# A change to a kernel

A Trainium2 kernel in Tile for eight cores. Each change is traced through the code before it is run; then its result is given, and at the end why.

## The inputs

From the reference program:

~~~python
D_MODEL = 1024
BATCH = 1
SEQ = 256
DEPTH = 1
CHUNK = 64
RNN_WIDTH = 1024
RNN_BLOCKS = 16
RNN_BLOCK_DIM = RNN_WIDTH // RNN_BLOCKS
CONV_WIDTH = 4
LRU_C = 8.0
FOX_HEADS = 16
FOX_HEAD_DIM = 64
FOX_WIDTH = FOX_HEADS * FOX_HEAD_DIM
QUERY_BLOCK = 128
N_BRANCHES = 2
IN_COLS = 2 * RNN_WIDTH + 3 * FOX_WIDTH + FOX_HEADS + N_BRANCHES * D_MODEL
N_EXPERTS = 32
TOP_K = 4
D_FF = 1024
SWIGLU_LIMIT = 7.0
SWIGLU_ALPHA = 1.702
RMS_EPS = 1e-6
kernel_name = "hybrid_rglru_fox_moe_block"
_drawn_inputs = setup_float32
def setup_float32(seed: int = 0) -> dict:
    key = jax.random.key(0)
    ks = jax.random.split(key, 24)
    f32 = jnp.float32
    nrm = lambda k, shape, scale: jax.random.normal(k, shape, f32) * scale
    u = jax.random.uniform(ks[9], (RNN_WIDTH,), f32, 0.9, 0.999)
    sig_l = u ** (1.0 / LRU_C)
    lru_lambda = jnp.log(sig_l) - jnp.log1p(-sig_l)
    return {
        "x": nrm(ks[0], (BATCH, SEQ, D_MODEL), 1.0),
        "g_mix": 1.0 + nrm(ks[1], (D_MODEL,), 0.02),
        "w_in": nrm(ks[2], (D_MODEL, IN_COLS), D_MODEL ** -0.5),
        "conv_w": nrm(ks[3], (CONV_WIDTH, RNN_WIDTH), CONV_WIDTH ** -0.5),
        "conv_b": nrm(ks[4], (RNN_WIDTH,), 0.01),
        "w_rg": nrm(ks[5], (RNN_BLOCKS, RNN_BLOCK_DIM, RNN_BLOCK_DIM), RNN_BLOCK_DIM ** -0.5),
        "b_rg": nrm(ks[6], (RNN_WIDTH,), 0.01),
        "w_ig": nrm(ks[7], (RNN_BLOCKS, RNN_BLOCK_DIM, RNN_BLOCK_DIM), RNN_BLOCK_DIM ** -0.5),
        "b_ig": nrm(ks[8], (RNN_WIDTH,), 0.01),
        "lru_lambda": lru_lambda,
        "b_f": 2.0 + nrm(ks[10], (FOX_HEADS,), 0.1),
        "w_lru_out": nrm(ks[11], (RNN_WIDTH, D_MODEL), RNN_WIDTH ** -0.5),
        "w_fox_out": nrm(ks[12], (FOX_WIDTH, D_MODEL), FOX_WIDTH ** -0.5),
        "w_o": nrm(ks[13], (D_MODEL, D_MODEL), D_MODEL ** -0.5),
        "g_ffn": 1.0 + nrm(ks[14], (D_MODEL,), 0.02),
        "w_router": nrm(ks[15], (D_MODEL, N_EXPERTS), D_MODEL ** -0.5),
        "b_router": nrm(ks[16], (N_EXPERTS,), 0.01),
        "w_gate_up": nrm(ks[17], (N_EXPERTS, D_MODEL, 2 * D_FF), D_MODEL ** -0.5),
        "b_gate_up": nrm(ks[18], (N_EXPERTS, 2 * D_FF), 0.01),
        "w_down": nrm(ks[19], (N_EXPERTS, D_FF, D_MODEL), D_FF ** -0.5),
        "b_down": nrm(ks[20], (N_EXPERTS, D_MODEL), 0.01),
        "g_final": 1.0 + nrm(ks[21], (D_MODEL,), 0.02),
    }
def setup_float32(seed=0):
    import zlib
    import numpy as np
    out = dict(_drawn_inputs(seed))
    spreads = {}
    factors = {'b_rg': 26.616, 'b_ig': 25.74, 'b_gate_up': 8.0, 'b_down': 8.0, 'g_final': 20.972}
    for name, (base, spread) in spreads.items():
        noise = np.random.default_rng([zlib.crc32(name.encode()), seed]).standard_normal(out[name].shape)
        drawn = base * np.exp(spread * noise) if base else spread * noise
        out[name] = __import__('jax').numpy.asarray(drawn.astype(out[name].dtype))
    for name, factor in factors.items():
        out[name] = (out[name] * factor).astype(out[name].dtype)
    return out
def setup_inputs():
    return {k: jnp.asarray(v).astype(jnp.bfloat16) for k, v in setup_float32(0).items()}
~~~

## The kernel

This version passes the check below. Lines that stand in the diff are not repeated here, as marked.

~~~python
import numpy as np
import ml_dtypes
import concourse.bass as bass
import concourse.tile as tile
from concourse import mybir
_N_CORES = 8
_ALL = ("core_a", "core_b", "hbm")
# ... lines 8 to 17 stand in the diff
        "conv_w": (None, _ALL),
        "conv_b": (_ALL,),
        "w_rg": (_ALL, None, None),
        "b_rg": (_ALL,),
        "w_ig": (_ALL, None, None),
        "b_ig": (_ALL,),
        "lru_lambda": (_ALL,),
        "b_f": (_ALL,),
        "w_lru_out": (None, _ALL),
        "w_fox_out": (None, _ALL),
        "w_o": (_ALL, None),
        "w_gate_up": (_ALL, None, None),
        "b_gate_up": (_ALL, None),
        "w_down": (_ALL, None, None),
# ... lines 32 to 52 stand in the diff
    groups = [list(range(_N_CORES))]
# ... lines 54 to 71 stand in the diff
            sems=7,
        ) as cc:
# ... lines 74 to 211 stand in the diff
    V.tensor_scalar(sp4, sp, 4.0, None, ALU.mult)
# ... lines 213 to 240 stand in the diff
    pk = proj("k")
    V.tensor_copy(kT[:], pk[:])
    plx = proj("lx")
    xpad = sb.tile([128, 260], F32, name="xpad")
    V.memset(xpad[:, 0:4], 0.0)
    S.copy(xpad[:, 4:260], plx[:])
    xc = sb.tile([128, 256], F32, name="xc")
# ... lines 248 to 255 stand in the diff
    thr = sb.tile([128, 256], F32, name="thr", tag="s1")
    thi = sb.tile([128, 256], F32, name="thi", tag="s2")
    S.activation(thr[:], pg[:, 0, :], ACT.Tanh, bias=hbr, scale=0.5)
    S.activation(thi[:], pg[:, 1, :], ACT.Tanh, bias=hbi, scale=0.5)
    av = sb.tile([128, 256], F32, name="av", tag="s3")
    tl = sb.tile([128, 256], F32, name="tl", tag="s4")
    S.activation(av[:], thr[:], ACT.Exp, bias=nsp4, scale=nsp4)
    S.activation(tl[:], thr[:], ACT.Tanh, bias=sp4, scale=sp4)
# ... lines 264 to 269 stand in the diff
    S.copy(zg[:], plg[:])
    S.activation(z2[:], plg[:], ACT.Square)
    V.tensor_scalar(z2[:], z2[:], 0.044715, 1.0, ALU.mult, ALU.add)
# ... lines 273 to 346 stand in the diff
            T.matmul(pAB[:, i, :], w[:, k, :], y[:, k, :], start=(k == 0), stop=(k == 7))
# ... lines 348 to 356 stand in the diff
            T.matmul(pp2[:], mg[:, h * 128:h * 128 + 128], wo[:, n * 512:n * 512 + 512], start=True, stop=True)
            if n:
                S.mul(part[:, h, n * 512:n * 512 + 512], pp2[:], 0.5)
# ... lines 360 to 365 stand in the diff
            for h in range(2):
                T.matmul(b[32 * q:32 * q + 32, :], sel[h], r[:, h, q * 256:q * 256 + 256],
                         start=(h == 0), stop=(h == 1), tile_position=(0, 32 * q))
# ... lines 369 to 392 stand in the diff
            T.matmul(plo[:], xt[:, f, q * 32:q * 32 + 32], wrg[:, q * 2 + f, :],
                     start=(q == 0 and f == 0), stop=(q == 3 and f == 1))
    lg = sb.tile([32, 32], F32, name="lg")
    V.scalar_tensor_tensor(lg[:], plo[:], rs2[0:32, :], brb[:], ALU.mult, ALU.add)
    t8 = sb.tile([32, 8], F32, name="t8")
    V.max(t8[:], lg[:])
    r8 = sb.tile([32, 8], F32, name="r8")
    V.memset(r8[:], -3.0e38)
    V.tensor_copy(r8[:, 0:4], t8[:, 0:4])
    lr = sb.tile([32, 32], F32, name="lr")
    V.match_replace(lr[:], r8[:], lg[:], -3.0e38)
    mk = sb.tile([32, 32], F32, name="mk")
    V.tensor_tensor(mk[:], lr[:], lg[:], ALU.not_equal)
    nm = sb.tile([32, 3], F32, name="nm")
    V.tensor_scalar(nm[:, 0:1], t8[:, 0:1], -1.0, None, ALU.mult)
    e4 = sb.tile([32, 4], F32, name="e4")
    S.activation(e4[:], t8[:, 0:4], ACT.Exp, bias=nm[:, 0:1], accum_out=nm[:, 1:2])
    ew = sb.tile([32, 32], F32, name="ew")
    S.activation(ew[:], lg[:], ACT.Exp, bias=nm[:, 0:1])
    V.reciprocal(nm[:, 2:3], nm[:, 1:2])
    wt = sb.tile([32, 32], F32, name="wt")
    V.scalar_tensor_tensor(wt[:], ew[:], nm[:, 2:3], mk[:], ALU.mult, ALU.mult)
    bcast(Wl[:], wt[:], 4, rearrange="R (h j) (S e) -> S (R j) (h e)", sizes={"h": 2, "e": 4, "S": 8})
# ... lines 416 to 422 stand in the diff
    P = sb.tile([128, 2, 4, CAP], BF, name="P", tag="s4")
# ... lines 424 to 430 stand in the diff
            for h in range(2):
                T.matmul(b[:, f, :], tall[:, d2 * 2 + h, f * 128:f * 128 + 128], P[:, h, :, :],
                         start=(h == 0), stop=(h == 1))
        if d2 % 2:
            S.copy(tg[:, d2 * 2:d2 * 2 + 2, :], b[:])
        else:
            V.tensor_copy(tg[:, d2 * 2:d2 * 2 + 2, :], b[:])
    Pw = sb.tile([128, 2, 4, CAP], BF, name="Pw", tag="s5")
    for h in range(2):
        V.tensor_tensor(Pw[:, h, :, :], P[:, h, :, :],
                        Wl[:, 4 * h:4 * h + 4].unsqueeze(2).broadcast_to([128, 4, CAP]), ALU.mult)
# ... lines 442 to 498 stand in the diff
            b = bank([128, 512], F32, "cmb")
            T.matmul(b[:], WT[:, h, :], bdn[:, ns], start=True, stop=False)
            for pi in range(2):
                T.matmul(b[:], Gm[:, pi, h, :], ys[pi][:, ns], start=False, stop=(pi == 1))
            if n:
# ... lines 504 to 518 stand in the diff
~~~

## The check

Each version is built for the chip and then run in the instruction-level simulator with its race detector on. The run must end, and the outputs must be finite and agree with the reference within bounds. A version can fail by a data race, a semaphore race, a deadlock, NaN or inf, wrong values, a read of memory that it has not written, or a refusal by the build. The simulator fills memory that was never written with NaN and refuses most reads of bytes that still belong to an earlier tile. Tile gives a tile its slot at its first write; tiles of one tag take their slots in the order in which the code first writes them, while other ready work may be reordered; a deadlock over slots is found when the kernel is built.

## Change 1, to the kernel above

~~~diff
--- before.py
+++ after.py
@@ -8,10 +8,12 @@
 ACT = mybir.ActivationFunctionType
 ALU = mybir.AluOpType
 BF = mybir.dt.bfloat16
+FH = mybir.dt.float16
 F32 = mybir.dt.float32
+I32 = mybir.dt.int32
 AX = mybir.AxisListType
 CAP = 64
-NCH = 25
+NCH = 24
 EPS = 1e-6
 def input_shard_spec() -> dict[str, tuple]:
     return {
@@ -32,21 +34,13 @@
         "b_down": (_ALL, None),
     }
 def _constants():
-    c = np.zeros((128, 1152), np.float32)
-    p = np.arange(128)
-    c[:, 0:128] = np.eye(128)
-    c[:, 128:256] = np.where(p[None, :] <= p[:, None], 0.0, -1e30)
-    c[:, 256:384] = p[:, None] < p[None, :]
+    c = np.zeros((9, 128, 64), np.float32)
     for h in range(2):
         for j in range(16):
             for r in range(8):
-                c[r * 16 + j, 384 + 32 * h + h * 16 + j] = 1.0
-    c[:, 448:576] = (p[:, None] % 32) == (p[None, :] % 32)
-    c[:, 576:640] = np.arange(64)[None, :]
-    c[:, 640:768] = 1.0
-    c[0:4, 768:896] = (p[None, :] // 32) == np.arange(4)[:, None]
-    c[0:4, 896:1152] = (np.arange(256)[None, :] // 64) == np.arange(4)[:, None]
-    return c.astype(ml_dtypes.bfloat16)
+                c[0, r * 16 + j, 32 * h + h * 16 + j] = 1.0
+                c[1 + r, r * 16 + j, 32 * h + h * 16 + j] = 1.0
+    return c.reshape(9 * 128, 64).astype(ml_dtypes.bfloat16)
 def kernel(tc: tile.TileContext, ins: dict, outs: list) -> None:
     nc = tc.nc
     out = outs[0]
@@ -54,18 +48,17 @@
     cdram = nc.inline_tensor(_constants(), name="consts")
     with (
         tc.sbuf_pool(name="sb", bufs=1) as sb,
-        tc.sbuf_pool(name="wch", bufs=NCH) as wgu_pool,
+        tc.sbuf_pool(name="wch", bufs=NCH) as wpool,
         tc.sbuf_pool(name="work", bufs=2) as wk,
         tc.psum_pool(name="ps", bufs=8) as ps,
     ):
         def bank(shape, dt=F32, name="b"):
             return ps.tile(shape, dt, name=name, tag="bank")
-        Ylru = sb.tile([128, 8, 256], BF, name="Ylru")
-        Yfox = sb.tile([128, 8, 256], BF, name="Yfox")
-        rx2 = sb.tile([128, 2, 1024], BF, name="rx2")
-        tall = sb.tile([128, 8, 256], BF, name="tall")
+        Ylru = sb.tile([128, 8, 256], FH, name="Ylru")
+        Yfox = sb.tile([128, 8, 256], FH, name="Yfox")
+        rx2 = sb.tile([128, 2, 1024], FH, name="rx2")
+        tall = sb.tile([128, 8, 256], FH, name="tall")
         Wl = sb.tile([128, 8], F32, name="Wl")
-        rfin, fin = rx2, Ylru
         with tc.collective(
             replica_groups=groups,
             shared_outs=[t[:] for t in (Ylru, Yfox, rx2, tall, Wl)],
@@ -74,138 +67,183 @@
             def bcast(dst, src, k, **pat):
                 inc = cc.remote_dma_broadcast_einops(dst, src, remote_sem=cc.sems[k], **pat)
                 cc.wait_inc(cc.sems[k], inc, acquire=[dst])
-            _body(tc, nc, ins, out, cdram, sb, wgu_pool, wk, bank, bcast,
-                  Ylru, Yfox, rx2, tall, Wl, rfin, fin)
-def _body(tc, nc, ins, out, cdram, sb, wgu_pool, wk, bank, bcast,
-          Ylru, Yfox, rx2, tall, Wl, rfin, fin):
+            _body(tc, nc, ins, out, cdram, sb, wpool, wk, bank, bcast, Ylru, Yfox, rx2, tall, Wl)
+def _body(tc, nc, ins, out, cdram, sb, wpool, wk, bank, bcast, Ylru, Yfox, rx2, tall, Wl):
     V, S, T, G = nc.vector, nc.scalar, nc.tensor, nc.gpsimd
     pid_sp = nc.sync.snap(nc.sync.partition_id())
-    pid_act = nc.scalar.snap(nc.scalar.partition_id())
-    loads = []
+    chunks = []
     def stream(dst, src, depth=3):
         d = nc.sync.dma_start(out=dst, in_=src)
-        if len(loads) >= depth:
+        if len(chunks) >= depth:
             tc.add_manual_dep(
-                d.ins, loads[-depth].ins.name,
+                d.ins, chunks[-depth].ins.name,
                 mybir.DependencyInfo(mybir.DependencyClass.Sync, mybir.DependencyReason.DATA),
                 reason="bounded loads in flight")
-        loads.append(d)
-        return d
+        chunks.append(d)
     xs = sb.tile([128, 2, 1024], BF, name="xs", tag="A4")
     xv = ins["x"].rearrange("b (h p) d -> p (b h) d", p=128)
+    prm = sb.tile([24, 128], BF, name="prm")
     for h in range(2):
         nc.sync.dma_start(out=xs[:, h, :], in_=xv[:, h, :])
-    cst = sb.tile([128, 1152], BF, name="cst")
-    nc.scalar.dma_start(out=cst[:], in_=cdram[:])
-    prm = sb.tile([16, 128], BF, name="prm")
     nc.scalar.dma_start(out=prm[0:8, :], in_=ins["g_mix"].rearrange("(k p) -> k p", p=128))
     nc.scalar.dma_start(out=prm[8:12, :], in_=ins["conv_w"][:, :])
     for i, n in enumerate(("conv_b", "b_rg", "b_ig", "lru_lambda")):
         nc.scalar.dma_start(out=prm[12 + i:13 + i, :], in_=ins[n].rearrange("(o p) -> o p", o=1))
+    nc.scalar.dma_start(out=prm[16:24, :], in_=ins["g_ffn"].rearrange("(k p) -> k p", p=128))
     winv = ins["w_in"].rearrange("(k p) n -> p k n", p=128)
     wf = sb.tile([128, 8, 2], BF, name="wf")
-    nc.sync.dma_start(out=wf[:], in_=winv[:, :, bass.ds(pid_sp * 2 + 5120, 2)])
     w_sec = {}
-    for n, o in (("q", 2048), ("k", 3072), ("lx", 0), ("lg", 1024), ("gl", 5136), ("gf", 6160), ("v", 4096)):
+    def load_sec(n, o):
         w_sec[n] = sb.tile([128, 8, 128], BF, name="w_" + n, tag="w_" + n)
         nc.sync.dma_start(out=w_sec[n][:], in_=winv[:, :, bass.ds(pid_sp * 128 + o, 128)])
+    nc.sync.dma_start(out=wf[:], in_=winv[:, :, bass.ds(pid_sp * 2 + 5120, 2)])
     bfr = sb.tile([2, 1], BF, name="bfr")
-    nc.scalar.dma_start(out=bfr[:], in_=ins["b_f"].rearrange("(p o) -> p o", o=1))
-    bd = sb.tile([128, 2, 128], BF, name="bd")
-    G.memset(bd[:], 0.0)
+    nc.sync.dma_start(out=bfr[:], in_=ins["b_f"].rearrange("(p o) -> p o", o=1))
+    load_sec("q", 2048)
+    load_sec("k", 3072)
+    load_sec("lx", 0)
+    wgt = sb.tile([128, 2, 64], BF, name="wgt")
     for gi, n in enumerate(("w_rg", "w_ig")):
-        for b in range(2):
-            nc.scalar.dma_start(out=bd[64 * b:64 * b + 64, gi, 64 * b:64 * b + 64], in_=ins[n][b, :, :])
+        nc.sync.dma_start(out=wgt[:, gi, :], in_=ins[n].rearrange("b i j -> (b i) j"))
+    load_sec("v", 4096)
+    load_sec("lg", 1024)
+    load_sec("gl", 5136)
+    load_sec("gf", 6160)
+    sels = sb.tile([128, 2, 64], BF, name="sels")
+    nc.sync.dma_start(out=sels[:, 0, :], in_=cdram[0:128, :])
+    nc.sync.dma_start(out=sels[:, 1, :], in_=cdram[bass.ds(pid_sp * 128 + 128, 128), :])
     wlo = sb.tile([128, 8, 128], BF, name="wlo")
     wfo = sb.tile([128, 8, 128], BF, name="wfo")
     wo = sb.tile([128, 1024], BF, name="wo")
     stream(wlo[:], ins["w_lru_out"].rearrange("(p k) n -> p k n", k=8))
     stream(wfo[:], ins["w_fox_out"].rearrange("(p k) n -> p k n", k=8))
     stream(wo[:], ins["w_o"][:, :])
-    xo = sb.tile([128, 256], BF, name="xo")
-    xov = ins["x"].rearrange("b (h s) (q f) -> q (b h) s f", h=2, q=4)
-    for q in range(4):
-        for h in range(2):
-            nc.scalar.dma_start(
-                out=xo[q * 32 + h * 16:q * 32 + h * 16 + 16, :],
-                in_=xov[q, h, bass.ds(pid_act * 16, 16), :])
     gq = sb.tile([4, 2, 256], BF, name="gq")
-    nc.scalar.dma_start(out=gq[:, 0, :], in_=ins["g_ffn"].rearrange("(q f) -> q f", q=4))
-    nc.scalar.dma_start(out=gq[:, 1, :], in_=ins["g_final"].rearrange("(q f) -> q f", q=4))
+    nc.sync.dma_start(out=gq[:, 0, :], in_=ins["g_ffn"].rearrange("(q f) -> q f", q=4))
+    nc.sync.dma_start(out=gq[:, 1, :], in_=ins["g_final"].rearrange("(q f) -> q f", q=4))
     brr = sb.tile([1, 32], BF, name="brr")
-    nc.scalar.dma_start(out=brr[:], in_=ins["b_router"].rearrange("(o e) -> o e", o=1))
+    nc.sync.dma_start(out=brr[:], in_=ins["b_router"].rearrange("(o e) -> o e", o=1))
     wr = sb.tile([128, 8, 32], BF, name="wr")
-    nc.scalar.dma_start(out=wr[:], in_=ins["w_router"].rearrange("(k p) e -> p k e", p=128))
-    gfr = sb.tile([8, 128], BF, name="gfr")
-    nc.scalar.dma_start(out=gfr[:], in_=ins["g_ffn"].rearrange("(k p) -> k p", p=128))
+    nc.sync.dma_start(out=wr[:], in_=ins["w_router"].rearrange("(k p) e -> p k e", p=128))
     bgu = sb.tile([4, 2048], BF, name="bgu")
-    nc.scalar.dma_start(out=bgu[:], in_=ins["b_gate_up"][:, :])
+    nc.sync.dma_start(out=bgu[:], in_=ins["b_gate_up"][:, :])
     bdn = sb.tile([4, 1024], BF, name="bdn")
-    nc.scalar.dma_start(out=bdn[:], in_=ins["b_down"][:, :])
+    nc.sync.dma_start(out=bdn[:], in_=ins["b_down"][:, :])
     wgu, wdn = [None] * 4, [None] * 4
     guv = ins["w_gate_up"].rearrange("e (k p) n -> e p k n", p=128)
     dnv = ins["w_down"].rearrange("e (k p) n -> e p k n", p=128)
     def chunk(src):
-        t = wgu_pool.tile([128, 2048], BF, name="wch", tag="wch")
+        t = wpool.tile([128, 2048], BF, name="wch", tag="wch")
         stream(t[:], src)
         return t
     def load_gu(e):
         wgu[e] = [chunk(guv[e, :, k, :]) for k in range(8)]
     def load_dn(e):
         wdn[e] = [chunk(dnv[e, :, k:k + 2, :]) for k in range(0, 8, 2)]
-    load_gu(0); load_gu(1); load_dn(0)
-    ident, maskb, tri = cst[:, 0:128], cst[:, 128:256], cst[:, 256:384]
-    sel = [cst[:, 384:416], cst[:, 416:448]]
-    ones = cst[:, 640:768]
-    qsel = cst[0:4, 768:896]
-    onesrow = cst[0:1, 640:768]
-    esel4 = cst[0:4, 896:1152]
+    load_gu(0)
+    load_gu(1)
+    load_dn(0)
+    load_dn(1)
+    onesb = sb.tile([128, 128], BF, name="onesb")
+    ident = sb.tile([128, 128], BF, name="ident")
+    identh = sb.tile([128, 128], FH, name="identh")
     identf = sb.tile([128, 128], F32, name="identf")
-    V.tensor_copy(identf[:], ident)
+    tri = sb.tile([128, 128], BF, name="tri")
+    maskb = sb.tile([128, 128], BF, name="maskb")
+    iota = sb.tile([128, CAP], F32, name="iota")
+    bd = sb.tile([128, 2, 128], BF, name="bd")
+    qT = sb.tile([128, 2, 256], FH, name="qT")
+    V.memset(onesb[:], 1.0)
+    G.affine_select(ident[:], onesb[:], pattern=[[-1, 128]], compare_op=ALU.is_equal, fill=0.0, base=0,
+                    channel_multiplier=1)
+    G.affine_select(tri[:], onesb[:], pattern=[[1, 128]], compare_op=ALU.is_gt, fill=0.0, base=0,
+                    channel_multiplier=-1)
+    V.tensor_copy(identh[:], ident[:])
+    V.tensor_copy(identf[:], ident[:])
+    G.tensor_scalar(maskb[:], tri[:], -1e30, None, ALU.mult)
+    G.memset(bd[:], 0.0)
+    G.memset(qT[:], 0.0)
+    G.iota(iota[:], pattern=[[1, CAP]], base=-1000, channel_multiplier=0, allow_small_or_imprecise_dtypes=True)
+    ones = onesb[:]
+    onesrow = onesb[0:1, :]
+    sel = [sels[:, 0, 0:32], sels[:, 0, 32:64]]
+    own = [sels[:, 1, 0:32], sels[:, 1, 32:64]]
     m32 = sb.tile([128, 128], F32, name="m32")
-    V.tensor_copy(m32[:], cst[:, 448:576])
-    iota = sb.tile([128, 64], F32, name="iota")
-    V.tensor_scalar(iota[:], cst[:, 576:640], -1000.0, None, ALU.add)
-    esel = sb.tile([2, 2, 128], F32, name="esel")
-    for h in range(2):
-        V.tensor_scalar(esel[:, h, :], cst[0:2, 640:768], identf[0:2, h:h + 1], None, ALU.mult)
+    id32 = sb.tile([32, 4, 32], BF, name="id32")
+    V.tensor_copy(id32[:], ident[0:32, 0:32].unsqueeze(1).broadcast_to([32, 4, 32]))
+    pm = bank([128, 128], F32, "pm")
+    T.matmul(pm[:], id32[:], id32[:], start=True, stop=True)
+    S.copy(m32[:], pm[:])
+    qsel = sb.tile([4, 4, 32], BF, name="qsel")
+    V.tensor_copy(qsel[:], ident[0:4, 0:4].unsqueeze(2).broadcast_to([4, 4, 32]))
     onesf = sb.tile([2, 256], F32, name="onesf")
     V.memset(onesf[:], 1.0)
-    pp = bank([128, 16], BF, "pp")
-    T.transpose(pp[:], prm[:], ident[0:16, 0:16])
-    par = sb.tile([128, 16], F32, name="par")
+    pp = bank([128, 24], BF, "pp")
+    T.transpose(pp[:], prm[:], ident[0:24, 0:24])
+    par = sb.tile([128, 24], F32, name="par")
     V.tensor_copy(par[:], pp[:])
-    epst = sb.tile([128, 1], F32, name="epst")
-    V.memset(epst[:], EPS)
-    def rsqrt(dst, ssq):
-        S.activation(dst, ssq, ACT.Ln, bias=epst[:], scale=1.0 / 1024)
-        S.activation(dst, dst, ACT.Exp, scale=-0.5)
-    hT = sb.tile([128, 8, 256], BF, name="hT")
+    def rsqrt_mean(dst, ssq, n, tg):
+        m = sb.tile([128, n], F32, name="nm_" + tg)
+        a = sb.tile([128, n], F32, name="na_" + tg)
+        V.tensor_scalar(m[:], ssq, 1.0 / 1024, EPS, ALU.mult, ALU.add)
+        V.tensor_scalar(a[:].bitcast(I32), m[:].bitcast(I32), 1, None, ALU.logical_shift_right)
+        V.tensor_scalar(dst.bitcast(I32), a[:].bitcast(I32), -1.0, float(0x5F3759DF), ALU.mult, ALU.add)
+        for _ in range(3):
+            if n == 1:
+                V.scalar_tensor_tensor(a[:], dst, dst, m[:], ALU.mult, ALU.mult)
+            else:
+                V.tensor_tensor(a[:], dst, dst, ALU.mult)
+                V.tensor_tensor(a[:], a[:], m[:], ALU.mult)
+            V.tensor_scalar(a[:], a[:], -0.5, 1.5, ALU.mult, ALU.add)
+            V.tensor_tensor(dst, dst, a[:], ALU.mult)
+    hT = sb.tile([128, 8, 256], FH, name="hT")
     st = sb.tile([128, 4], F32, name="st")
-    xn = sb.tile([128, 2, 1024], BF, name="xn", tag="B4")
+    xn = sb.tile([128, 2, 1024], FH, name="xn", tag="B4")
     junk = sb.tile([128, 1024], BF, name="junk")
     for h in range(2):
         S.activation(junk[:], xs[:, h, :], ACT.Square, accum_out=st[:, h:h + 1])
-        rsqrt(st[:, 2 + h:3 + h], st[:, h:h + 1])
+    rsqrt_mean(st[:, 2:4], st[:, 0:2], 2, "a")
+    for h in range(2):
         V.tensor_scalar(xn[:, h, :], xs[:, h, :], st[:, 2 + h:3 + h], None, ALU.mult)
-        pt = bank([128, 8, 128], BF, "pt")
+        pt = bank([128, 8, 128], FH, "pt")
         for k in range(8):
-            T.transpose(pt[:, k, :], xn[:, h, k * 128:k * 128 + 128], ident)
-        V.tensor_tensor(hT[:, :, h * 128:h * 128 + 128], pt[:],
-                        par[:, 0:8].unsqueeze(2).broadcast_to([128, 8, 128]), ALU.mult)
+            T.transpose(pt[:, k, :], xn[:, h, k * 128:k * 128 + 128], identh[:])
+        V.tensor_tensor(hT[:, 0:5, h * 128:h * 128 + 128], pt[:, 0:5, :],
+                        par[:, 0:5].unsqueeze(2).broadcast_to([128, 5, 128]), ALU.mult)
+        for k in range(5, 8):
+            S.mul(hT[:, k, h * 128:h * 128 + 128], pt[:, k, :], par[:, k:k + 1])
+    def proj(n):
+        b = bank([128, 256], F32, "pj_" + n)
+        for k in range(8):
+            T.matmul(b[:], w_sec[n][:, k, :], hT[:, k, :], start=(k == 0), stop=(k == 7))
+        return b
+    bff = sb.tile([2, 1], F32, name="bff")
+    V.tensor_copy(bff[:], bfr[:])
+    pf = bank([2, 256], F32, "pf")
+    for k in range(8):
+        T.matmul(pf[:], wf[:, k, :], hT[:, k, :], start=(k == 0), stop=(k == 7))
+    fz = sb.tile([2, 256], F32, name="fz")
+    fa = sb.tile([2, 256], F32, name="fa")
+    ncl = sb.tile([2, 256], F32, name="ncl")
     sm = sb.tile([128, 16], F32, name="sm")
     ab, ee, w1, d1, z0, nu, de, sp, sp4, nsp4, hbr, hbi = (sm[:, i:i + 1] for i in range(12))
     lam = par[:, 15:16]
     V.scalar_tensor_tensor(ab, lam, -1.0, lam, ALU.mult, ALU.max)
     S.activation(ee, ab, ACT.Exp, scale=-1.0)
     V.tensor_scalar(w1, ee, 1.0, None, ALU.add)
+    V.tensor_scalar(fz[:], pf[:], bff[:], -1.0, ALU.add, ALU.mult)
+    V.scalar_tensor_tensor(fa[:], fz[:], -1.0, fz[:], ALU.mult, ALU.max)
+    S.activation(fa[:], fa[:], ACT.Exp, scale=-1.0)
+    S.activation(fa[:], fa[:], ACT.Ln, bias=1.0)
+    S.activation(nu, w1, ACT.Ln)
+    V.scalar_tensor_tensor(fz[:], fz[:], 0.0, fa[:], ALU.max, ALU.add)
+    V.tensor_tensor_scan(ncl[:], onesf[:], fz[:], 0.0, ALU.mult, ALU.add)
     V.tensor_scalar(d1, w1, -1.0, None, ALU.add)
     V.tensor_scalar(z0, d1, 0.0, None, ALU.is_equal)
-    S.activation(nu, w1, ACT.Ln)
+    V.tensor_add(de, d1, z0)
+    V.reciprocal(de, de)
     V.tensor_add(nu, nu, z0)
-    V.tensor_add(de, d1, z0)
     V.tensor_tensor(nu, nu, ee, ALU.mult)
-    V.reciprocal(de, de)
     V.tensor_tensor(nu, nu, de, ALU.mult)
     V.tensor_scalar(sp, lam, -1.0, 0.0, ALU.mult, ALU.max)
     V.tensor_add(sp, sp, nu)
@@ -213,28 +251,7 @@
     V.tensor_scalar(nsp4, sp, -4.0, None, ALU.mult)
     V.tensor_scalar(hbr, par[:, 13:14], 0.5, None, ALU.mult)
     V.tensor_scalar(hbi, par[:, 14:15], 0.5, None, ALU.mult)
-    bff = sb.tile([2, 1], F32, name="bff")
-    V.tensor_copy(bff[:], bfr[:])
-    def proj(n):
-        b = bank([128, 256], F32, "pj_" + n)
-        for k in range(8):
-            T.matmul(b[:], w_sec[n][:, k, :], hT[:, k, :], start=(k == 0), stop=(k == 7))
-        return b
-    pf = bank([2, 256], F32, "pf")
-    for k in range(8):
-        T.matmul(pf[:], wf[:, k, :], hT[:, k, :], start=(k == 0), stop=(k == 7))
-    fz = sb.tile([2, 256], F32, name="fz")
-    fa = sb.tile([2, 256], F32, name="fa")
-    ncl = sb.tile([2, 256], F32, name="ncl")
-    V.tensor_scalar(fz[:], pf[:], bff[:], -1.0, ALU.add, ALU.mult)
-    S.activation(fa[:], fz[:], ACT.Abs)
-    S.activation(fa[:], fa[:], ACT.Exp, scale=-1.0)
-    S.activation(fa[:], fa[:], ACT.Ln, bias=1.0)
-    V.scalar_tensor_tensor(fz[:], fz[:], 0.0, fa[:], ALU.max, ALU.add)
-    V.tensor_tensor_scan(ncl[:], onesf[:], fz[:], 0.0, ALU.mult, ALU.add)
-    qT = sb.tile([128, 2, 256], BF, name="qT")
-    G.memset(qT[:], 0.0)
-    kT = sb.tile([128, 256], BF, name="kT")
+    kT = sb.tile([128, 256], FH, name="kT")
     pq = proj("q")
     for h in range(2):
         S.mul(qT[64 * h:64 * h + 64, h, :], pq[64 * h:64 * h + 64, :], 0.125)
@@ -248,8 +265,11 @@
     V.tensor_scalar(xc[:], xpad[:, 1:257], par[:, 8:9], par[:, 12:13], ALU.mult, ALU.add)
     for j in range(1, 4):
         V.scalar_tensor_tensor(xc[:], xpad[:, 1 + j:257 + j], par[:, 8 + j:9 + j], xc[:], ALU.mult, ALU.add)
-    xcb = sb.tile([128, 256], BF, name="xcb")
+    xcb = sb.tile([128, 256], FH, name="xcb")
     V.tensor_copy(xcb[:], xc[:])
+    for b in range(2):
+        bs = slice(64 * b, 64 * b + 64)
+        G.tensor_copy(bd[bs, :, bs], wgt[bs, :, :])
     pg = bank([128, 2, 256], F32, "pg")
     for gi in range(2):
         T.matmul(pg[:, gi, :], bd[:, gi, :], xcb[:], start=True, stop=True)
@@ -264,6 +284,13 @@
     a2 = sb.tile([128, 256], F32, name="a2", tag="s5")
     V.tensor_tensor(a2[:], av[:], av[:], ALU.mult)
     V.scalar_tensor_tensor(a2[:], a2[:], 1.0, tl[:], ALU.add, ALU.mult)
+    vv = sb.tile([128, 2, 128], FH, name="vv")
+    pv = bank([128, 2, 128], F32, "pv")
+    for h in range(2):
+        for k in range(8):
+            T.matmul(pv[:, h, :], hT[:, k, h * 128:h * 128 + 128], w_sec["v"][:, k, :],
+                     start=(k == 0), stop=(k == 7))
+    V.tensor_copy(vv[:], pv[:])
     plg = proj("lg")
     zg = sb.tile([128, 256], F32, name="zg")
     z2 = sb.tile([128, 256], F32, name="z2")
@@ -273,74 +300,62 @@
     V.tensor_tensor(z2[:], z2[:], zg[:], ALU.mult)
     S.activation(z2[:], z2[:], ACT.Tanh, scale=0.7978845608028654)
     V.scalar_tensor_tensor(zg[:], z2[:], 1.0, zg[:], ALU.add, ALU.mult)
+    V.tensor_scalar(a2[:], a2[:], 0.0, None, ALU.max)
+    S.activation(a2[:], a2[:], ACT.Sqrt)
+    V.scalar_tensor_tensor(thi[:], thi[:], 1.0, xc[:], ALU.add, ALU.mult)
+    V.scalar_tensor_tensor(a2[:], a2[:], 0.5, thi[:], ALU.mult, ALU.mult)
+    hr = sb.tile([128, 256], F32, name="hr", tag="s6")
+    V.tensor_tensor_scan(hr[:], av[:], a2[:], 0.0, ALU.mult, ALU.add)
+    ylru = sb.tile([128, 256], FH, name="ylru")
+    V.scalar_tensor_tensor(ylru[:], hr[:], 0.5, zg[:], ALU.mult, ALU.mult)
+    bcast(Ylru[:], ylru[:], 0, repeat="R (j k) t -> S (R j) k t", sizes={"k": 8})
+    ats = sb.tile([128, 2, 3, 2], F32, name="ats")
+    pbs = []
+    for qt in range(2):
+        kl = 128 * (qt + 1)
+        pb = sb.tile([128, 2, 256], FH, name=f"pb{qt}")
+        pe = sb.tile([128, 2, 256], F32, name="pe", tag="pe")
+        for h in range(2):
+            pS = bank([128, 256], F32, f"pS{qt}{h}")
+            T.matmul(pS[:, 0:kl], qT[:, h, qt * 128:qt * 128 + 128], kT[:, 0:kl], start=True, stop=False)
+            T.matmul(pS[:, 0:kl], identf[0:2, h:h + 1].broadcast_to([2, 128]), ncl[:, 0:kl], start=False, stop=False)
+            T.matmul(pS[:, kl - 128:kl], ident[:], maskb[:], start=False, stop=True)
+            V.tensor_reduce(ats[:, qt, 0, h:h + 1], pS[:, 0:kl], AX.X, ALU.max, negate=True)
+            S.activation(pe[:, h, 0:kl], pS[:, 0:kl], ACT.Exp, bias=ats[:, qt, 0, h:h + 1],
+                         accum_out=ats[:, qt, 1, h:h + 1])
+        V.reciprocal(ats[:, qt, 2, :], ats[:, qt, 1, :])
+        for h in range(2):
+            V.tensor_scalar(pb[:, h, 0:kl], pe[:, h, 0:kl], ats[:, qt, 2, h:h + 1], None, ALU.mult)
+        pbs.append(pb)
+    PT = sb.tile([128, 2, 3, 128], FH, name="PT")
+    pPT = bank([128, 2, 3, 128], FH, "pPT")
+    for h in range(2):
+        T.transpose(pPT[:, h, 0, :], pbs[0][:, h, 0:128], identh[:])
+        T.transpose(pPT[:, h, 1, :], pbs[1][:, h, 0:128], identh[:])
+        T.transpose(pPT[:, h, 2, :], pbs[1][:, h, 128:256], identh[:])
+    V.tensor_copy(PT[:], pPT[:])
+    py = bank([128, 256], F32, "py")
+    for h in range(2):
+        hs = slice(64 * h, 64 * h + 64)
+        T.matmul(py[hs, :], vv[:, 0, hs], PT[:, h, 0:2, :], start=True, stop=False)
+        T.matmul(py[hs, 128:256], vv[:, 1, hs], PT[:, h, 2, :], start=False, stop=True)
+    yfox = sb.tile([128, 256], FH, name="yfox")
+    V.tensor_copy(yfox[:], py[:])
+    bcast(Yfox[:], yfox[:], 1, repeat="R (j k) t -> S (R j) k t", sizes={"k": 8})
     thg = sb.tile([128, 2, 256], F32, name="thg")
     for i, n in enumerate(("gl", "gf")):
         pgt = proj(n)
         S.activation(thg[:, i, :], pgt[:], ACT.Tanh, scale=0.5)
-    V.tensor_scalar(a2[:], a2[:], 1e-30, None, ALU.max)
-    S.activation(a2[:], a2[:], ACT.Ln)
-    S.activation(a2[:], a2[:], ACT.Exp, scale=0.5)
-    V.scalar_tensor_tensor(thi[:], thi[:], 1.0, xc[:], ALU.add, ALU.mult)
-    V.scalar_tensor_tensor(a2[:], a2[:], 0.5, thi[:], ALU.mult, ALU.mult)
-    hr = sb.tile([128, 256], F32, name="hr", tag="s6")
-    V.tensor_tensor_scan(hr[:], av[:], a2[:], 0.0, ALU.mult, ALU.add)
-    ylru = sb.tile([128, 256], BF, name="ylru")
-    V.scalar_tensor_tensor(ylru[:], hr[:], 0.5, zg[:], ALU.mult, ALU.mult)
-    bcast(Ylru[:], ylru[:], 0, repeat="R (j k) t -> S (R j) k t", sizes={"k": 8})
-    vv = sb.tile([128, 2, 128], BF, name="vv")
-    pv = bank([128, 2, 128], F32, "pv")
-    for h in range(2):
-        for k in range(8):
-            T.matmul(pv[:, h, :], hT[:, k, h * 128:h * 128 + 128], w_sec["v"][:, k, :],
-                     start=(k == 0), stop=(k == 7))
-    S.copy(vv[:], pv[:])
-    ats = sb.tile([128, 2, 3, 2], F32, name="ats")
-    pbs = []
-    for qt in range(2):
-        kl = 128 * (qt + 1)
-        pS = [bank([128, 256], F32, f"pS{qt}{h}") for h in range(2)]
-        for h in range(2):
-            T.matmul(pS[h][:, 0:kl], qT[:, h, qt * 128:qt * 128 + 128], kT[:, 0:kl], start=True, stop=False)
-            T.matmul(pS[h][:, 0:kl], esel[:, h, :], ncl[:, 0:kl], start=False, stop=False)
-            T.matmul(pS[h][:, kl - 128:kl], ident, maskb, start=False, stop=True)
-            V.tensor_reduce(ats[:, qt, 0, h:h + 1], pS[h][:, 0:kl], AX.X, ALU.max, negate=True)
-        pb = sb.tile([128, 2, 256], BF, name=f"pb{qt}")
-        for h in range(2):
-            S.activation(pb[:, h, 0:kl], pS[h][:, 0:kl], ACT.Exp, bias=ats[:, qt, 0, h:h + 1],
-                         accum_out=ats[:, qt, 1, h:h + 1])
-        V.reciprocal(ats[:, qt, 2, :], ats[:, qt, 1, :])
-        for h in range(2):
-            V.tensor_scalar(pb[:, h, 0:kl], pb[:, h, 0:kl], ats[:, qt, 2, h:h + 1], None, ALU.mult)
-        pbs.append(pb)
-    pPT = bank([128, 2, 3, 128], BF, "pPT")
-    for h in range(2):
-        T.transpose(pPT[:, h, 0, :], pbs[0][:, h, 0:128], ident)
-        T.transpose(pPT[:, h, 1, :], pbs[1][:, h, 0:128], ident)
-        T.transpose(pPT[:, h, 2, :], pbs[1][:, h, 128:256], ident)
-    PT = sb.tile([128, 2, 3, 128], BF, name="PT")
-    V.tensor_copy(PT[:], pPT[:])
-    py = bank([128, 256], F32, "py")
-    for h in range(2):
-        hs = slice(64 * h, 64 * h + 64)
-        T.matmul(py[hs, :], vv[:, 0, hs], PT[:, h, 0:2, :], start=True, stop=False)
-        T.matmul(py[hs, 128:256], vv[:, 1, hs], PT[:, h, 2, :], start=False, stop=True)
-    yfox = sb.tile([128, 256], BF, name="yfox")
-    V.tensor_copy(yfox[:], py[:])
-    bcast(Yfox[:], yfox[:], 1, repeat="R (j k) t -> S (R j) k t", sizes={"k": 8})
     pgb = bank([128, 2, 256], F32, "pgb")
-    T.matmul(pgb[:], qsel, gq[:], start=True, stop=True)
+    T.matmul(pgb[:], qsel[:], gq[:], start=True, stop=True)
     gqb = sb.tile([128, 2, 256], F32, name="gqb", tag="w_lg")
     S.copy(gqb[:], pgb[:])
     pbr = bank([32, 32], F32, "pbr")
     T.matmul(pbr[:], onesrow[:, 0:32], brr[:], start=True, stop=True)
     brb = sb.tile([32, 32], F32, name="brb")
     S.copy(brb[:], pbr[:])
-    pgr = bank([128, 8], BF, "pgr")
-    T.transpose(pgr[:], gfr[:], ident[0:8, 0:8])
-    gfc = sb.tile([128, 8], F32, name="gfc")
-    V.tensor_copy(gfc[:], pgr[:])
     wrg = sb.tile([128, 8, 32], F32, name="wrg", tag="s1")
-    V.tensor_tensor(wrg[:], wr[:], gfc[:].unsqueeze(2).broadcast_to([128, 8, 32]), ALU.mult)
+    V.tensor_tensor(wrg[:], wr[:], par[:, 16:24].unsqueeze(2).broadcast_to([128, 8, 32]), ALU.mult)
     pAB = bank([128, 2, 256], F32, "pAB")
     for i, (w, y) in enumerate(((wlo, Ylru), (wfo, Yfox))):
         for k in range(8):
@@ -348,9 +363,9 @@
     mm = sb.tile([128, 2, 256], F32, name="mm", tag="w_lx")
     for i in range(2):
         V.scalar_tensor_tensor(mm[:, i, :], thg[:, i, :], 1.0, pAB[:, i, :], ALU.add, ALU.mult)
-    mg = sb.tile([128, 256], BF, name="mg")
+    mg = sb.tile([128, 256], FH, name="mg")
     V.tensor_tensor(mg[:], mm[:, 0, :], mm[:, 1, :], ALU.add)
-    part = sb.tile([128, 2, 1024], BF, name="part", tag="A4")
+    part = sb.tile([128, 2, 1024], FH, name="part", tag="B4")
     for h in range(2):
         for n in range(2):
             pp2 = bank([128, 512], F32, "pp2")
@@ -360,6 +375,13 @@
             else:
                 V.tensor_scalar(part[:, h, n * 512:n * 512 + 512], pp2[:], 0.5, None, ALU.mult)
     bcast(rx2[:], part[:], 2, rearrange="R (S j) h d -> S (R j) h d")
+    pxo = bank([128, 256], F32, "pxo")
+    for q in range(4):
+        for h in range(2):
+            T.matmul(pxo[32 * q:32 * q + 32, :], own[h], xs[:, h, q * 256:q * 256 + 256],
+                     start=(h == 0), stop=(h == 1), tile_position=(0, 32 * q))
+    xo = sb.tile([128, 256], F32, name="xo", tag="s6")
+    S.copy(xo[:], pxo[:])
     def rank_sum(r):
         b = bank([128, 256], F32, "rs")
         for q in range(4):
@@ -369,24 +391,24 @@
         return b
     stat = sb.tile([128, 8], F32, name="stat")
     junk2 = sb.tile([128, 256], F32, name="junk2")
-    def rstd_of(x, c):
+    def rstd_of(x, c, tg):
         S.activation(junk2[:], x, ACT.Square, accum_out=stat[:, c:c + 1])
         b = bank([128, 1], F32, "rq")
         T.matmul(b[:], m32[:], stat[:, c:c + 1], start=True, stop=True)
-        rsqrt(stat[:, c + 1:c + 2], b[:])
+        rsqrt_mean(stat[:, c + 1:c + 2], b[:], 1, tg)
         return stat[:, c + 1:c + 2]
     prs = rank_sum(rx2)
     x2 = sb.tile([128, 256], F32, name="x2")
     V.tensor_tensor(x2[:], prs[:], xo[:], ALU.add)
-    rs2 = rstd_of(x2[:], 0)
-    tq = sb.tile([128, 256], BF, name="tq")
+    rs2 = rstd_of(x2[:], 0, "b")
+    tq = sb.tile([128, 256], FH, name="tq")
     V.scalar_tensor_tensor(tq[:], x2[:], rs2, gqb[:, 0, :], ALU.mult, ALU.mult)
     bcast(tall[:], tq[:], 3, repeat="R (g j) f -> S (R j) g f", sizes={"g": 8})
     pxt = bank([128, 2, 128], F32, "pxt")
     for f in range(2):
         T.transpose(pxt[:, f, :], x2[:, f * 128:f * 128 + 128], identf[:])
     xt = sb.tile([128, 2, 128], F32, name="xt", tag="s3")
-    V.tensor_copy(xt[:], pxt[:])
+    S.copy(xt[:], pxt[:])
     plo = bank([32, 32], F32, "plo")
     for q in range(4):
         for f in range(2):
@@ -416,7 +438,7 @@
     mb = sb.tile([128, 8], BF, name="mb")
     V.tensor_scalar(mb[:], Wl[:], 0.0, None, ALU.is_gt)
     ppos = bank([128, 8], F32, "ppos")
-    T.matmul(ppos[:], tri, mb[:], start=True, stop=False)
+    T.matmul(ppos[:], tri[:], mb[:], start=True, stop=False)
     T.matmul(ppos[:, 4:8], ones, mb[:, 0:4], start=False, stop=True)
     pos = sb.tile([128, 8], F32, name="pos")
     V.scalar_tensor_tensor(pos[:], mb[:], -1000.0, ppos[:], ALU.mult, ALU.add)
@@ -424,7 +446,7 @@
     for h in range(2):
         V.tensor_tensor(P[:, h, :, :], iota[:].unsqueeze(1).broadcast_to([128, 4, CAP]),
                         pos[:, 4 * h:4 * h + 4].unsqueeze(2).broadcast_to([128, 4, CAP]), ALU.is_equal)
-    tg = sb.tile([128, 8, 256], BF, name="tg", tag="B4")
+    tg = sb.tile([128, 8, 256], FH, name="tg", tag="A4")
     for d2 in range(4):
         b = bank([128, 2, 256], F32, "ptg")
         for f in range(2):
@@ -442,57 +464,63 @@
     pG = bank([128, 2, 2, 128], BF, "pG")
     for pi in range(2):
         for h in range(2):
-            T.transpose(pG[:, pi, h, :], Pw[:, h, 2 * pi:2 * pi + 2, :], ident)
-    Gm = sb.tile([128, 2, 2, 128], BF, name="Gm", tag="s6")
+            T.transpose(pG[:, pi, h, :], Pw[:, h, 2 * pi:2 * pi + 2, :], ident[:])
+    Gm = sb.tile([128, 2, 2, 128], BF, name="Gm", tag="s1")
     V.tensor_scalar(Gm[:], pG[:], 0.5, None, ALU.mult)
     wlb = sb.tile([128, 8], BF, name="wlb")
     V.tensor_copy(wlb[:], Wl[:])
     pWT = bank([4, 2, 128], BF, "pWT")
     for h in range(2):
-        T.transpose(pWT[:, h, :], wlb[:, 4 * h:4 * h + 4], ident)
+        T.transpose(pWT[:, h, :], wlb[:, 4 * h:4 * h + 4], ident[:])
     WT = sb.tile([4, 2, 128], BF, name="WT")
     V.tensor_copy(WT[:], pWT[:])
-    ys = []
-    rest = {0: (lambda: load_dn(1), lambda: load_gu(2)), 1: (lambda: load_dn(2),), 2: (lambda: load_gu(3), lambda: load_dn(3))}
-    for pi in range(2):
-        hh = []
-        for e in (2 * pi, 2 * pi + 1):
-            for f in rest.get(e, ()):
-                f()
-            es = slice(CAP * e, CAP * e + CAP)
-            bs = []
-            for half in range(2):
-                b = bank([128, 8, CAP], F32, f"gu{half}")
-                for m in range(8):
-                    c = half * 1024 + m * 128
-                    T.matmul(b[:, m, :], bgu[:, c:c + 128], esel4[:, CAP * e:CAP * e + CAP], start=True, stop=False)
-                    for k in range(8):
-                        T.matmul(b[:, m, :], wgu[e][k][:, c:c + 128], tg[:, k, es], start=False, stop=(k == 7))
-                bs.append(b)
-            ga = wk.tile([128, 8, CAP], BF, name="ga")
-            th = wk.tile([128, 8, CAP], BF, name="th")
-            up = wk.tile([128, 8, CAP], BF, name="up")
-            he = wk.tile([128, 8, CAP], BF, name="he")
-            V.tensor_scalar(ga[:], bs[0][:], 7.0, None, ALU.min)
-            S.activation(th[:], ga[:], ACT.Tanh, scale=0.851)
-            V.tensor_scalar(up[:], bs[1][:], 7.0, -7.0, ALU.min, ALU.max)
-            V.scalar_tensor_tensor(ga[:], th[:], 1.0, ga[:], ALU.add, ALU.mult)
-            V.scalar_tensor_tensor(he[:], up[:], 1.0, ga[:], ALU.add, ALU.mult)
-            hh.append(he)
-        y = sb.tile([128, 1024], BF, name=f"y{pi}", tag=("w_q", "w_k")[pi])
+    def gate_up(e):
+        es = slice(CAP * e, CAP * e + CAP)
+        bs = []
+        oneh = ident[0:4, e:e + 1].broadcast_to([4, CAP])
+        for half in range(2):
+            b = bank([128, 8, CAP], F32, f"gu{half}")
+            for m in range(8):
+                c = half * 1024 + m * 128
+                T.matmul(b[:, m, :], bgu[:, c:c + 128], oneh, start=True, stop=False)
+                for k in range(8):
+                    T.matmul(b[:, m, :], wgu[e][k][:, c:c + 128], tg[:, k, es], start=False, stop=(k == 7))
+            bs.append(b)
+        ga = wk.tile([128, 8, CAP], BF, name="ga")
+        th = wk.tile([128, 8, CAP], BF, name="th")
+        up = wk.tile([128, 8, CAP], BF, name="up")
+        he = sb.tile([128, 8, CAP], FH, name=f"he{e}")
+        V.tensor_scalar(ga[:], bs[0][:], 7.0, None, ALU.min)
+        S.activation(th[:], ga[:], ACT.Tanh, scale=0.851)
+        V.tensor_scalar(up[:], bs[1][:], 7.0, -7.0, ALU.min, ALU.max)
+        V.scalar_tensor_tensor(ga[:], th[:], 1.0, ga[:], ALU.add, ALU.mult)
+        V.scalar_tensor_tensor(he[:], up[:], 1.0, ga[:], ALU.add, ALU.mult)
+        return he
+    ys = [sb.tile([128, 1024], BF, name=f"y{pi}", tag=("w_q", "w_k")[pi]) for pi in range(2)]
+    def down(pi, hh):
         for n in range(2):
             b = bank([128, 512], F32, "dn")
             for i in range(2):
                 e = 2 * pi + i
                 for m in range(8):
-                    T.matmul(b[64 * i:64 * i + 64, :], hh[i][:, m, :], wdn[e][m // 2][:, (m % 2) * 1024 + n * 512:(m % 2) * 1024 + n * 512 + 512],
+                    T.matmul(b[64 * i:64 * i + 64, :], hh[i][:, m, :],
+                             wdn[e][m // 2][:, (m % 2) * 1024 + n * 512:(m % 2) * 1024 + n * 512 + 512],
                              start=(m == 0), stop=(m == 7), tile_position=(0, 64 * i))
             if n:
-                S.copy(y[:, n * 512:n * 512 + 512], b[:])
+                S.copy(ys[pi][:, n * 512:n * 512 + 512], b[:])
             else:
-                V.tensor_copy(y[:, n * 512:n * 512 + 512], b[:])
-        ys.append(y)
-    pf2 = sb.tile([128, 2, 1024], BF, name="pf2", tag="A4")
+                V.tensor_copy(ys[pi][:, n * 512:n * 512 + 512], b[:])
+    load_gu(2)
+    h0 = gate_up(0)
+    load_gu(3)
+    h1 = gate_up(1)
+    down(0, (h0, h1))
+    load_dn(2)
+    h2 = gate_up(2)
+    load_dn(3)
+    h3 = gate_up(3)
+    down(1, (h2, h3))
+    pf2 = sb.tile([128, 2, 1024], FH, name="pf2", tag="B4")
     for n in range(2):
         for h in range(2):
             ns = slice(n * 512, n * 512 + 512)
@@ -504,15 +532,16 @@
                 S.copy(pf2[:, h, ns], b[:])
             else:
                 V.tensor_copy(pf2[:, h, ns], b[:])
-    bcast(rfin[:], pf2[:], 5, rearrange="R (S j) h d -> S (R j) h d")
-    prf = rank_sum(rfin)
+    bcast(rx2[:], pf2[:], 5, rearrange="R (S j) h d -> S (R j) h d")
+    prf = rank_sum(rx2)
     x3 = sb.tile([128, 256], F32, name="x3", tag="s2")
     V.tensor_tensor(x3[:], prf[:], x2[:], ALU.add)
-    rs3 = rstd_of(x3[:], 2)
+    rs3 = rstd_of(x3[:], 2, "c")
     oq = sb.tile([128, 256], BF, name="oq")
     V.scalar_tensor_tensor(oq[:], x3[:], rs3, gqb[:, 1, :], ALU.mult, ALU.mult)
-    bcast(fin[:], oq[:], 6, repeat="R (g j) f -> S (R j) g f", sizes={"g": 8})
-    finv = fin[:].rearrange("p (q h) f -> p q h f", h=2)
+    fin = Ylru[:].bitcast(BF)
+    bcast(fin, oq[:], 6, repeat="R (g j) f -> S (R j) g f", sizes={"g": 8})
+    finv = fin.rearrange("p (q h) f -> p q h f", h=2)
     ov = out.rearrange("b (h p) (q f) -> p (b h) q f", h=2, q=4)
     for h in range(2):
         (nc.sync, nc.scalar)[h].dma_start(out=ov[:, h, :, :], in_=finv[:, :, h, :])
~~~

### Trace

1. Hunks in order.
- Header: `FH` and `I32` added; `NCH` 25 to 24.
- `_constants`: now 9 blocks of 128 by 64 (one shared selector, eight per core).
- Shared tiles `Ylru`, `Yfox`, `rx2`, `tall` become fp16; the aliases `rfin`, `fin` go.
- Loads: `prm` has 24 rows; `wgt`, `sels` are new; the `xo` DMAs and `gfr` go; `load_dn(1)` moves ahead of the compute.
- Masks are made on chip; `rsqrt_mean` replaces Ln and Exp.
- Gate and forget arithmetic is reordered; `bd` is filled by Pool copies; V projection moves earlier; a Sqrt replaces Ln/Exp; softmax goes through `pe`; gate projections come later.
- Tags: `part` and `pf2` to B4, `tg` to A4, `xo` to s6, `Gm` to s1.
- Own rows come by matmul into `pxo`; experts are split into `gate_up` and `down`; `fin` is a bf16 view of `Ylru`.

2. Constants. `c[1 + r, r * 16 + j, 32 * h + h * 16 + j]` flattens to 1152 rows. Core 0 reads rows 128..255; core 7 reads 7*128+128 = 1024 to 1151, the last row. `own[h]` sends partition 16*pid+j to column 16*h+j. For q=3, h=1 the matmul fills `pxo[96:128]` from `xs[:, 1, 768:1024]`, and h=0 with `start` comes first. Row 32q+16h+j gets x row 128h+16pid+j, which is what the removed DMA loaded. All 32 columns of `own[h]` exist, with zeros in the other half, so all 128 partitions are written.

3. On-chip masks. `tri`: f - p > 0 keeps 1.0, else 0.0, matching `p[:, None] < p[None, :]`. `maskb` is tri times -1e30: zero (possibly negative) for f <= p, -1e30 otherwise; same as before, and in bf16 range. `iota` runs -1000 to -937, all exact in fp32. `ident` is 1 at f = p. `id32.T @ id32` is 1 where columns agree modulo 32, and each sum has a single nonzero term. `qsel[p, q, j]` is ident[p, q], the former block row. `onesb` is written by `V.memset` before the Pool selects. The Pool operands are all SBUF, so the PSUM ban does not apply.

4. Broadcast operands. `identf[0:2, h:h + 1].broadcast_to([2, 128])` is a step-0 stationary operand; its product with `ncl` is row h in every output partition, the job of `esel`. `ident[0:4, e:e + 1].broadcast_to([4, CAP])` picks row e of `bgu`. Both operands of each are of one dtype (fp32 with fp32, bf16 with bf16). Dim 0 stays the partition dim.

5. Do fp16 by bf16 matmuls break a rule? `w_sec` is bf16 and `hT` fp16; likewise `sel` with `rx2`, `tall` with `P`, `he` with `wdn`. The stationary operand is loaded by its own instruction, and both dtypes are two bytes. The Trainium skill does not say that the two must match. No line shown settles the builder's view; this stays a small residual risk. Transposes keep one dtype: `xn` with `identh` into an fp16 `pt`, `pbs` with `identh` into an fp16 `pPT`, `prm`, `Pw` and `wlb` with bf16 `ident`. `pt` is 8*128*2 = 2048 bytes, one bank; `pPT` is 1536. The outputs here are unit-step runs of even length, each starting on a 4-byte boundary, so the two-slot writing of 2-byte transposes lands in place.

6. `rsqrt_mean`. The shift is on int32 views with a logical op; the page on scalar operands (the Trainium skill, "DVE: scalar operands, raw-bit mode") says such shifts are exact on the 32-bit lane. The next line mixes no bit op: `a * -1.0 + 1597463007.0` in fp32. Does fp32 rounding of integers near 5e8 spoil it? The error is up to about a hundred units in a mantissa of 2^23, around 1e-5 relative, and it only changes the seed. The classic seed is within 3.5 %; three Newton steps take it to about 2e-3, 5e-6, then fp32 level. The result stays below 2^31 and positive. For n == 1 the scalar is `dst` [128,1] and `m` is the tensor; the product is dst*dst*m. `ssq` may be PSUM, a single PSUM input. `st[:, 0:2]` has both halves written by the two accumulations before the call.

7. Parameters and gates. `prm` rows are 0..7, 8..11, 12..15, 16..23: all 24 written before the transpose. `par[:, 16:24]` replaces `gfc`. `pt` is read by VectorE for k 0..4 and by ScalarE for 5..7. That is two engines reading one bank; the language's tracking serialises same-bank pairs of two engines within one tensor. All eight columns of `hT` get written. `fa` as max(-fz, fz) equals Abs. `z0`, `de` and `nu` keep their data order, and `nu` is written by Ln before `V.tensor_add(nu, nu, z0)`.

8. `bd`. `G.memset(bd[:], 0.0)` precedes `G.tensor_copy(bd[bs, :, bs], wgt[bs, :, :])`. For b=1 the destination is [64, 2, 64] from partitions 64..127, and the source is the same partitions of `wgt`, loaded for both gi as 128 rows. The overlap on Pool is a tracked write after write on the same cores' partitions.

9. Sqrt and softmax. `a2` is clamped at 0 before Sqrt, so no NaN. `pe` has tag "pe" and one slot; for qt=0 only columns 0..127 are written and read, for qt=1 all 256. The second tile waits for the reads by `pb` of the first; those reads need only qt=0 data, so the wait ends. `pPT` reads `pbs[0][:, h, 0:128]`, which is written. Probabilities are at most 1 in fp16; `he` is at most about 8*14 = 112. No fp16 overflow.

10. Tags. A4: `xs`, then `tg`; the last `xs` reads are the `pxo` matmuls, earlier in code. B4: `xn`, `part`, `pf2`; `part` is read by bcast 2, long done when `pf2` starts. s1: `thr`, `wrg`, `Gm`, with `wrg` last read by `plo`. s6: `hr`, `xo`; `hr` is read by `ylru` first. No tag makes a tile wait on something that itself needs that tile.

11. Weight slots. Before compute, 8+8+4+4 = 24 chunks fill 24 slots exactly. `load_gu(2)` then needs gate-up 0's eight slots. Could this be a cycle? The matmuls of `gate_up(0)` read only `wgu[0]`, `tg`, `bgu` and `ident`; they free the slots. `load_gu(3)` takes gate-up 1's slots after `gate_up(1)`. `load_dn(2)` needs four slots freed by `down(0)`, which uses h0, h1, `wdn[0]`, `wdn[1]`, all already loaded; `load_dn(3)` follows the same way. The depth-3 dependency points only backwards. On the sync queue only the output store comes behind these loads among printed lines. The question closes.

12. PSUM slots. Eight banks, each tile read soon after. `gate_up(0)` and `gate_up(1)` use two each, and `ga`, `th`, `up` have two slots; `he0..he3` own separate tiles, so h0 survives until `down(0)`. In `down`, the two i groups write partitions 0..63 and 64..127 of one bank: disjoint quadrants, so each `start` clears only its own bits.

13. Space. Per partition, removed: one chunk 4096, `cst` 2304, `he` pairs 2048, `esel` 1024, `xo` 512, small ones about 320. Added: nine 256-byte tiles 2304, `pe` 2048, four `he` 4096, small norms. The total shrinks by more than 1 KiB.

14. Cross-core reuse. `rx2` is written again by bcast 5. A sender reaches it only after `tall` from every core, and each core's `tq` follows its first `rank_sum(rx2)`. `fin` over `Ylru`: bcast 6 follows receipt of bcast 5 from all, and so all `pAB` reads. The view has the same bytes, and `acquire=[dst]` receives that bf16 view; `oq` is bf16 as well. The seven semaphores keep one use each.

15. Weighing. No step ended in a fault. The riskiest new accesses are the full 24-slot pool, closed by `down(0, (h0, h1))` standing before `load_dn(2)` and needing nothing later, and the bf16 view of `Ylru`, closed by the bcast 5 dependency. The residual doubt is builder acceptance of mixed 16-bit matmuls and of the int32 shift with an immediate. The forecast is a pass.

Verdict before the run: it passes the check (chance of passing: 80 in 100).

### Result

The version passed the check.

## Why change 1 passed

A near version was refused by the build:

~~~text
ValueError: Not enough space for pool "wch" with 112 kb per partition, max_allocated=0 in MemoryType.SB. There was 111.4375 kb per partition left
Pool allocated at kernel.py:62
~~~

From that version to this one:

~~~diff
--- before.py
+++ after.py
@@ -14,5 +14,5 @@
 AX = mybir.AxisListType
 CAP = 64
-NCH = 28
+NCH = 24
 EPS = 1e-6
 def input_shard_spec() -> dict[str, tuple]:
~~~

The tightest place is SBUF. Each `wch` slot is `[128, 2048]` in bf16, 4 KiB per partition, so `NCH` sets the pool's size directly. With 28 slots the build asked for 112 KiB and, by the message, 111.4375 KiB were left: short by 0.5625 KiB. `NCH = 24` asks for 96 KiB and leaves 15.4375 KiB by the same figure. The rule that decides comes from the message: the whole pool must fit in the space per partition that is left for it.

Fewer slots then raise the question of a slot deadlock. Before the compute, `load_gu(0)`, `load_gu(1)`, `load_dn(0)` and `load_dn(1)` take 8+8+4+4 = 24 slots, all of them. `load_gu(2)` reuses the slots that `gate_up(0)` reads, `load_gu(3)` those of `gate_up(1)`; `load_dn(2)` and `load_dn(3)` reuse those of `down(0, (h0, h1))`. Each of these readers needs only chunks already loaded, so the waits end.

Across cores, `rx2` is refilled by bcast 5 only after the sender's expert work, which needs `tall` from every core; each core's `tq` follows its own `prs = rank_sum(rx2)`. The `fin` view of `Ylru` is likewise filled after bcast 5 has come from all.

The trace in hindsight. The forecast was right. Step 11 carries most of it: 24 chunks in 24 slots, each reuse waiting on finished work; step 14 closes the cross-core reuse.

Step 8 is false in "on the same cores' partitions": the Q7 cores are counted from the start partition of the operand, so in the `G.tensor_copy` for b=1 core 0 takes partitions 64 to 79, which core 4 of `G.memset(bd[:], 0.0)` wrote. Program order on Pool alone does not order those two writes on the chip.

Step 13 holds as a net change against the version that passed with 25 slots; it gives no figure for the space left, which is the limit the near version met.

The pass settles step 5's doubt for the builder and simulator: mixed fp16 and bf16 matmul operands were accepted, as was the int32 shift. On the chip this is not run.

To carry over. When a change alters a pool's `bufs` and moves loads earlier, multiply each tag's slot bytes by `bufs` and hold the sum over the pool's tags against the space left, then check that the reader freeing each reused slot needs nothing loaded later.
